# A change to a kernel

A Trainium2 kernel in raw Bass. Each change is traced through the code before it is run; then its result is given, and at the end why.

## The inputs

From the reference program:

~~~python
D_MODEL = 1024
BATCH = 1
SEQ = 256
DEPTH = 2
HEAD_DIM = 64
N_HEADS = D_MODEL // HEAD_DIM
A_HEADS = N_HEADS // 2
A_BRANCHES = ((128, 1), (512, 4), (2048, 16))
B_HEADS = N_HEADS - A_HEADS
B_Q_RANK = D_MODEL // 4
IDX_HEADS = 8
IDX_DIM = 32
TOPK_MAX = 256
C_HEADS = N_HEADS
C_KV_HEADS = C_HEADS // 8
C_WINDOW = 128
D_FF = 2816
NUM_BUCKETS = 32
MAX_DISTANCE = 2048
BLOCK = 128
EPS = 1e-6
N_EVEN = (DEPTH + 1) // 2
N_ODD = DEPTH // 2
A_W = A_HEADS * HEAD_DIM
B_W = B_HEADS * HEAD_DIM
EVEN_SIZES = (A_W, A_W, A_W, B_Q_RANK, B_W, B_W, IDX_DIM, IDX_HEADS)
EVEN_IN = sum(EVEN_SIZES)
ODD_SIZES = (C_HEADS * HEAD_DIM, C_KV_HEADS * HEAD_DIM, C_KV_HEADS * HEAD_DIM)
ODD_IN = sum(ODD_SIZES)
F32 = jnp.float32
GRID_W = 64
CTX_LEN = 256
NA_HEADS = 6
NA_WIN_R = 8
NA_WIN_C = 16
SG_GROUPS = 4
SG_CHUNK = 128
GQA_Q_HEADS = 6
GQA_KV_HEADS = 2
Q_BLOCK = 128
ROPE_THETA = 10000.0
D_A = NA_HEADS * HEAD_DIM
D_B = SG_GROUPS * HEAD_DIM
D_C = GQA_Q_HEADS * HEAD_DIM
def setup_inputs(seed=0):
    out = dict(first_inputs(seed))
    for name, value in second_inputs(seed + 1).items():
        if name != "x":
            out[name + "_2"] = value
    return out
def setup_inputs(seed=0):
    import zlib
    import numpy as np
    out = dict(_drawn_inputs(seed))
    spreads = {}
    factors = {'final_g': 2.779,
     'hyb_cq_g': 3.558,
     'swa_sinks': 4.459,
     'b_mod_2': 3.31,
     'rpb_2': 8.0,
     'b_s_2': 8.0,
     'g_sgu_2': 8.0,
     'g_q_2': 8.0,
     'g_k_2': 8.0,
     'g_out_2': 8.0}
    for name, (base, spread) in spreads.items():
        noise = np.random.default_rng([zlib.crc32(name.encode()), seed]).standard_normal(out[name].shape)
        drawn = base * np.exp(spread * noise) if base else spread * noise
        out[name] = jnp.asarray(drawn.astype(out[name].dtype))
    for name, factor in factors.items():
        out[name] = (out[name] * factor).astype(out[name].dtype)
    return out
~~~

## The kernel

This version passes the check below. Parts that the changes do not touch are left out, as marked.

~~~python
import math
from contextlib import ExitStack
import numpy as np
import concourse.bass as bass
from concourse import mybir
F32 = mybir.dt.float32
F32R = mybir.dt.float32r
ALU = mybir.AluOpType
ACT = mybir.ActivationFunctionType
AX = mybir.AxisListType
P = 128
D = 1024
KT = D // P
S = 256
FF = 2816
FB = FF // P
HD = 64
# ... lines 18 to 20 left out
NEG = -1.0e30
TAKEN = -3.0e38
TOPK = 64
UC = 384
UNIT = KT * UC
RING = 4
SPLIT = 4
CHUNKS = 3 * FB
# ... lines 29 to 37 left out
NVEC = _at
# ... lines 39 to 46 left out
NCONST = _at
# ... lines 48 to 90 left out
    def take(self, name, n):
        base = self.n.get(name, 0)
        self.n[name] = base + n
        return base
def tiles_cols(n):
    return -(-n // UC)
def build_program(nc, a):
    with ExitStack() as ctx:
        def sb(name, shape):
            return ctx.enter_context(nc.sbuf_tensor(name, shape, F32))
        def sb_r(name, shape):
            return ctx.enter_context(nc.sbuf_tensor(name, shape, F32R))
        def bank(name):
            return ctx.enter_context(nc.psum_tensor(name, [P, 512], F32))
        sems = {}
        def sem(name):
# ... lines 107 to 133 stand in the diff
        NLO = sb_r("normed_lo", [P, KT, S])
        GHI = [sb_r(f"hidden_hi{i}", [P, S]) for i in range(2)]
# ... lines 136 to 141 left out
        TB = flat[0:32, 384:400]
        ROW = flat[0:16, 512:896]
# ... lines 144 to 149 stand in the diff
        def cst(name, n=None):
            return con[:, CONST[name]:CONST[name] + (n or dict(CONST_PARTS)[name])]
# ... lines 152 to 160 left out
        LNS = small[:, 128:160].rearrange("p (t n) -> p t n", t=4)
# ... lines 162 to 164 left out
        SEL = SC[:, 5120:5632].rearrange("p (i s) -> p i s", i=2)
        SCORE = SC[:, 5632:6144].rearrange("p (i s) -> p i s", i=2)
# ... lines 167 to 170 left out
        NAB = BT[:, 0:12, :].rearrange("p (i h) s -> p i h s", i=2)
# ... lines 172 to 178 left out
        cnt = Count()
        stages = []
# ... lines 181 to 185 left out
        def by_tensor(n):
            base = cnt.take("unit_used", n)
            free.extend(("unit_used", base + j + 1) for j in range(n))
# ... lines 189 to 195 stand in the diff
                      rstd=cnt.take("rstd", len(groups)))
            if st["ln"]:
# ... lines 198 to 214 stand in the diff
                      split=cnt.take("w_split", CHUNKS), n_hi=cnt.take("n_hi", KT), n_split=cnt.take("n_split", KT),
                      act=cnt.take("hidden", FB), g_hi=cnt.take("hidden_hi", FB), exp=cnt.take("ffn_exp", FB), gated=cnt.take("gated", FB),
                      scaled=cnt.take("alpha", KT if resid else 0), res=cnt.take("resid", 8))
            free.extend(("w_split", st["split"] + at_down(d) + 1) for d in range(FB))
            if rms:
# ... lines 220 to 231 stand in the diff
            for j, job in enumerate(jobs):
                last[job["unit"]] = j
            for j, job in enumerate(jobs):
                job["slot"] = base + job["unit"]
                job["last"] = last[job["unit"]] == j
                job["done"] = ("unit_used", used + job["unit"] + 1) if job["last"] else \
                    ("proj", cnt.take("proj", 1) + 1)
                e = job["evac"]
                name = "resid" if e[0] == "resid" else {"act": "evac_act", "dve": "evac_dve"}[job["eng"]]
# ... lines 241 to 247 stand in the diff
            st = dict(kind=kind, **kw)
            for name, n in sizes.items():
# ... lines 250 to 252 left out
        def alternate(jobs):
            for j, job in enumerate(jobs):
                job.setdefault("eng", "act" if j % 2 == 0 else "dve")
            return jobs
        def in_block(b, tok=0, n=S):
            return lambda b_, t=tok: X[:, b_, t:t + n]
        def xs(tok):
            return lambda b: X[:, b, tok:tok + S]
        def ns(tok):
# ... lines 262 to 277 stand in the diff
            if mods is not None:
                kw.update(mods=mods, mod_unit=add_units("mod_units", 16 * mods, 16), mod_used=by_tensor(16),
                          mod_row=cnt.take("mod_row", 16), mod_sum=cnt.take("mod_sum", 1),
                          mod=cnt.take("mod", 1))
# ... lines 282 to 293 left out
        for layer in range(2):
# ... lines 295 to 300 left out
            if layer == 0:
# ... lines 302 to 314 left out
                for i in range(2):
                    jobs.append(token_job(7, 0, 128, i, VTE[:, i, 896:1024]))
                jobs.append(feature_job(7, 128, 32, PJE[0:32, 20, :], False))
# ... lines 318 to 324 stand in the diff
                jobs = [feature_job(0, b * P, P, PJE[:, 12 + b, :], True, src=cq, kts=2, kstep=512)
                        for b in range(4)]
# ... lines 327 to 333 left out
                for j in range(8):
                    mix = j < 4
                    pairs.append(dict(q=(lambda i, j=j: PJE[:, (j if j < 4 else 8 + j), i * P:(i + 1) * P]),
                                      k=(lambda h, i, j=j: PJE[:, 4 + j, 0:(i + 1) * P]),
                                      v=(lambda h, s, j=j: VTE[:, s, (2 * j + h) * HD:(2 * j + h + 1) * HD]),
# ... lines 339 to 346 stand in the diff
                    jobs.append(feature_job(b // 3, (b % 3) * P, P, PJE[:, b, :], True))
# ... lines 348 to 354 stand in the diff
                                      k=(lambda h, i: PJE[:, 8, 0:(i + 1) * P]),
                                      v=(lambda h, s: VTE[:, s, h * HD:(h + 1) * HD]),
                                      bias=(lambda h, i, j=j: BT[:, 8 * h + j, (1 - i) * P:2 * P]),
# ... lines 358 to 365 stand in the diff
        r = norm("rms", [range(KT)], xs(0), xs(0), lambda b: v("final_g", b), None, [],
                 each=blocks_of(r))
        x_now, c_now = r, ("load_ctx", 16)
        def modv(layer, which, stream):
            return lambda b: MOD[:, layer, which * 8 + b, stream:stream + 1]
        na_att = []
        for layer in range(2):
# ... lines 373 to 382 stand in the diff
                tok = streams[0] * S
# ... lines 384 to 400 left out
            for b in range(3):
# ... lines 402 to 408 stand in the diff
                                    g_mm=T // P, g_out=2 * (T // P)), layer=layer, T=T, ready=w)
# ... lines 410 to 428 left out
            if both:
# ... lines 430 to 434 left out
                for j in range(3):
                    pairs.append(dict(q=(lambda i, j=j: PJ[:, 8 + j, S + i * P:S + (i + 1) * P]),
                                      k=(lambda h, i: PJ[:, 11, S:2 * S]),
                                      v=(lambda h, s: VT[:, 2 + s, 384 + h * HD:384 + (h + 1) * HD]),
                                      bias=None, keys=lambda i: 2, sel=False, sink=None, dst=N[:, 5 + j, S:2 * S]))
            at = attention(pairs, ready=[("r_out", rp["r_out"] + len(items))], bias_ready=(f"bias{2 + layer}", 1))
            na_att.append(at)
            done = [("att_out", at["att_out"] + len(pairs)), ("g_out", gt["g_out"] + 2 * (T // P))]
            merged = []
# ... lines 444 to 452 stand in the diff
                q = norm("ln", [range(KT)], xs(t), xs(t), ln("ln1_g"), ln("ln1_b"), [r], ns(t), each=each)
                q = norm("ln", [range(KT)], xs(t), ns(t), modv(layer, 4, which), modv(layer, 3, which), [],
                         ns(t), each=blocks_of(q))
                q = ffn(("ffn2_units", layer * FB), t, [q], modv(layer, 5, which),
                        ahead=early if which == 0 else None)
# ... lines 458 to 463 left out
        landed = [sem(f"unit_landed{i}") for i in range(RING)]
        def unit_slot(n):
            return ring[n % RING]
        def wait_all(eng, pairs):
            for name, value in pairs:
                eng.wait_ge(sem(name), value)
# ... lines 470 to 574 left out
        def _(pe):
# ... lines 576 to 590 left out
            def ffn_stage(st):
# ... lines 592 to 619 left out
                if st["rms"]:
# ... lines 621 to 623 left out
                    last.then_inc(sem("ss"), 1)
# ... lines 625 to 627 left out
                with pe.Fori(0, trips) as i:
                    def turning(value, per):
                        return i * (RING * per) + value
                    for j in range(RING):
# ... lines 632 to 648 stand in the diff
                            else w[:, 1024 + k * 256 + job["off"] - 1024:1024 + k * 256 + job["off"] - 1024 + job["m"]]
                        lhs, rhs = (job["src"](k), cols) if job["tm"] else (cols, job["src"](k))
                        last = mm(acc[j % 4][0:job["m"], 0:job["n"]], lhs, rhs, start=k == 0,
                                  stop=k == job["kts"] - 1, skip_group_check=True)
                    last.then_inc(sem("unit_used" if job["last"] else "proj"), 1)
            def index_stage(st):
                wait_all(pe, st["ready"])
# ... lines 656 to 690 left out
                        pe.wait_ge(sem("att_out"), st["att_out"] + n - 1)
# ... lines 692 to 719 left out
                        last.then_inc(sem("unit_used"), 1)
# ... lines 721 to 733 left out
            def gate_stage(st):
# ... lines 735 to 737 left out
                for tb in range(T // P):
# ... lines 739 to 744 left out
                    last.then_inc(sem("g_mm"), 1)
            def rope_stage(st):
                for n, (b, s) in enumerate(st["items"]):
                    pe.wait_ge(sem("r_sq"), st["r_sq"] + n + 1)
                    if n >= 4:
                        pe.wait_ge(sem("r_rs"), st["r_rs"] + n - 3)
                    mm(head_bank[n % 4][:, 0:S], cst("halves"), SQ[:, n, :], start=True,
                       stop=True, skip_group_check=True).then_inc(sem("r_ss"), 1)
                for n in range(4):
# ... lines 754 to 766 stand in the diff
                    bias_rows()
        @block.scalar
        def _(act):
            fn = nc.scalar.activation
            steps = [0]
            def link(ins):
                steps[0] += 1
                ins.then_inc(sem("act_step"), 1)
                act.wait_ge(sem("act_step"), steps[0])
            def norm_stage(st):
                wait_all(act, st["ready"])
                n = 0
                for g, blocks in enumerate(st["groups"]):
                    for b in blocks:
                        if st["each"] and not st["ln"]:
                            wait_all(act, st["each"][n:n + 1])
                        if st["ln"]:
                            act.wait_ge(sem("cen"), st["cen"] + n + 1)
                            src = st["centred"](b)
                        else:
                            src = st["src"](b)
                        fn(SQ[:, n, :], src, ACT.Square).then_inc(sem("sq"), 1)
# ... lines 789 to 794 stand in the diff
                        act.wait_ge(sem("rms_out"), st["rstd_free"])
                    link(fn(RS[:, g, :], sum_bank[g][:, 0:S], ACT.Ln,
                            bias=eps, scale=1.0 / (len(blocks) * P)))
                    fn(RS[:, g, :], RS[:, g, :], ACT.Exp, scale=-0.5).then_inc(sem("rstd"), 1)
# ... lines 799 to 806 stand in the diff
                n = st["unit"] + u
                act.wait_ge(landed[n % RING], wait(16 * (n // RING + 1), 16 / RING))
                if at >= SPLIT:
                    act.wait_ge(sem("chunk_used"), wait(st["chunk"] + at - SPLIT + 1, 3))
                fn(WHI[at % SPLIT][:, :], unit_slot(n)[:, third * D:(third + 1) * D], ACT.Copy).then_inc(
                    sem("w_hi"), 1)
# ... lines 813 to 821 stand in the diff
                    wait_all(act, st["ready"])
                    if st["each"]:
                        wait_all(act, st["each"][0:1])
                    if not st["ahead"]:
                        ffn_ahead(st)
                    for k in range(KT):
                        if st["each"]:
                            wait_all(act, st["each"][k:k + 1])
                        fn(NHI[:, k, :], X[:, k, tok:tok + S], ACT.Identity, scale=st["rms"](k)).then_inc(
                            sem("n_hi"), 1)
# ... lines 832 to 835 left out
                        act.wait_ge(sem(st["ready"][0][0]), st["ready"][0][1] - KT + k + 1)
                        fn(NHI[:, k, :], N[:, k, tok:tok + S], ACT.Copy).then_inc(sem("n_hi"), 1)
# ... lines 838 to 842 left out
                    fn(RS[:, 0, :], RS[:, 0, :], ACT.Exp, scale=-0.5).then_inc(sem("rstd"), 1)
# ... lines 844 to 866 left out
                        hidden(d, True, turning)
# ... lines 868 to 878 stand in the diff
                for n in range(16):
                    i = n // 8
# ... lines 881 to 883 left out
                    fn(RELU[n % 2][:, 0:(i + 1) * P], acc[n % 2][:, 0:(i + 1) * P], ACT.Relu).then_inc(
# ... lines 885 to 918 left out
                    act.wait_ge(sem("unit_used"), st["mod_used"] + u + 1)
# ... lines 920 to 930 left out
            def gate_piece(proj_st, c):
                st = proj_st["gate"]
                chunks = gate_chunks(st)
                if c == 0:
                    wait_all(act, proj_st["gate_in"])
                if c < len(chunks):
                    if c >= 2:
                        act.wait_ge(sem("g_z"), st["g_z"] + c - 1)
                    fn(gate_tmp(c), chunks[c], ACT.Square).then_inc(sem("g_sq"), 1)
                    act.wait_ge(sem("g_w"), st["g_w"] + c + 1)
                    fn(gate_tmp(c), gate_tmp(c), ACT.Exp, scale=-GELU_C).then_inc(sem("g_e"), 1)
# ... lines 942 to 948 stand in the diff
                for n, (b, s) in enumerate(st["items"]):
                    fn(SQ[:, n, :], PJ[:, b, s * S:(s + 1) * S], ACT.Square).then_inc(sem("r_sq"), 1)
                for n, (b, s) in enumerate(st["items"]):
                    act.wait_ge(sem("r_ss"), st["r_ss"] + n + 1)
                    link(fn(SQ[:, n, :], head_bank[n % 4][:, 0:S], ACT.Ln, bias=eps,
                            scale=1.0 / HD))
                    fn(SQ[:, n, :], SQ[:, n, :], ACT.Exp, scale=-0.5).then_inc(sem("r_rs"), 1)
            act.dma_start(vec[:, :], a["vec"]).then_inc(sem("load_con"), 16)
            act.dma_start(con[:, :], a["con"]).then_inc(sem("load_con"), 16)
            nc.scalar.preload_act_table_set("natural_log_exp_and_others")
            act.wait_ge(sem("setup"), 1)
# ... lines 960 to 966 stand in the diff
        def _(dve):
            ve = nc.vector
            steps = [0]
            def link(ins):
                steps[0] += 1
                ins.then_inc(sem("dve_step"), 1)
                dve.wait_ge(sem("dve_step"), steps[0])
# ... lines 974 to 979 left out
            def norm_stage(st):
                if st["ln"]:
                    wait_all(dve, st["ready"])
                    dve.wait_ge(sem("mean"), st["mean"] + 1)
                    for b in range(st["nb"]):
                        ve.scalar_tensor_tensor(out=st["centred"](b), in0=mean_bank[:, 0:S], scalar=-1.0 / (st["nb"] * P),
# ... lines 986 to 991 stand in the diff
                    for b in blocks:
                        src = st["centred"](b) if st["ln"] else st["src"](b)
                        dst = st["centred"](b) if st["ln"] else st["dst"](b)
                        ve.scalar_tensor_tensor(out=dst, in0=src, scalar=st["gain"](b), in1=RS[:, g, :],
# ... lines 996 to 1001 stand in the diff
                n = st["unit"] + u
                dve.wait_ge(sem("w_hi"), wait(st["hi"] + at + 1, 3))
                ve.tensor_tensor(WLO[at % SPLIT][:, :], unit_slot(n)[:, third * D:(third + 1) * D],
                                 WHI[at % SPLIT][:, :].bitcast(F32), ALU.subtract).then_inc(sem("w_split"), 1)
# ... lines 1006 to 1013 stand in the diff
                    ffn_ahead(st)
                for k in range(KT):
                    dve.wait_ge(sem("n_hi"), st["n_hi"] + k + 1)
                    if st["rms"]:
                        ve.scalar_tensor_tensor(out=NLO[:, k, :], in0=X[:, k, tok:tok + S], scalar=st["rms"](k),
                                                in1=NHI[:, k, :].bitcast(F32), op0=ALU.mult,
                                                op1=ALU.subtract).then_inc(sem("n_split"), 1)
# ... lines 1021 to 1028 left out
                    dve.wait_ge(sem("rstd"), st["rstd"] + 1)
# ... lines 1030 to 1070 left out
            def residual(x, y, gain, post, value):
                if post:
                    ve.tensor_scalar(x, x, ALPHA, None, ALU.mult).then_inc(sem("alpha"), 1)
                    dve.wait_ge(sem("alpha"), value)
# ... lines 1075 to 1085 stand in the diff
                        residual(job["dst"], acc[j % 4][:, 0:S], 1.0 if gain is None else gain, gain is not None,
                                 job.get("scaled"))
# ... lines 1088 to 1095 stand in the diff
                    dve.wait_ge(sem("wx_t"), st["wx_t"] + i + 1)
                    ve.tensor_copy(WX[:, i, :], acc[2 + i][:, 0:8]).then_inc(sem("wx"), 1)
# ... lines 1098 to 1171 left out
                    ve.tensor_copy(pairs[n]["dst"], stat[n % 2][:, 0:S]).then_inc(sem("att_out"), 1)
# ... lines 1173 to 1189 left out
                    ve.tensor_scalar(m[:, 32:40, :], m[:, 32:40, :], 1.0, None, ALU.add).then_inc(sem("mod"), 1)
            def gate_piece(proj_st, c):
                st = proj_st["gate"]
                T = st["T"]
                chunks = gate_chunks(st)
                if c == 0:
                    wait_all(dve, proj_st["gate_in"])
                if c < len(chunks):
                    z, t = chunks[c], gate_tmp(c)
                    dve.wait_ge(sem("g_sq"), st["g_sq"] + c + 1)
                    link(ve.tensor_scalar(t, t, 0.044715, 1.0, ALU.mult, ALU.add))
                    ve.tensor_tensor(t, t, z, ALU.mult).then_inc(sem("g_w"), 1)
                    dve.wait_ge(sem("g_e"), st["g_e"] + c + 1)
                    link(ve.tensor_scalar(t, t, 1.0, None, ALU.add))
                    link(ve.reciprocal(t, t))
                    ve.tensor_tensor(z, z, t, ALU.mult).then_inc(sem("g_z"), 1)
                    dve.wait_ge(sem("g_z"), st["g_z"] + c + 1)
                    return
                for tb in range(T // P):
                    z = ZV[:, tb, :]
                    link(ve.tensor_reduce(LNS[:, tb, 0:1], z, AX.X, ALU.add))
                    link(ve.tensor_scalar(LNS[:, tb, 1:2], LNS[:, tb, 0:1], -1.0 / 256, None, ALU.mult))
                    ve.tensor_scalar(z, z, LNS[:, tb, 1:2], None, ALU.add).then_inc(sem("zc"), 1)
                for tb in range(T // P):
                    dve.wait_ge(sem("zr"), st["zr"] + tb + 1)
                    ve.tensor_scalar(ZV[:, tb, :], ZV[:, tb, :], LNS[:, tb, 4:5], None, ALU.mult).then_inc(
                        sem("zn"), 1)
# ... lines 1217 to 1268 left out
            link(ve.memset(CS[:, :, :], 0.0))
            ve.tensor_tensor(CS[:, :, 0:2], CTMP.rearrange("p (s k) -> p k s", s=2),
# ... lines 1271 to 1277 stand in the diff
                    bias_rows()
def column_units(w):
# ... lines 1280 to 1336 left out
~~~

## The check

Each version is built for the chip and then run in the instruction-level simulator with its race detector on. The run must end, and the outputs must be finite and agree with the reference within bounds. A version can fail by a data race, a semaphore race, a deadlock, NaN or inf, wrong values, a read of memory that it has not written, or a refusal by the build. The simulator fills memory that was never written with NaN and refuses most reads of bytes that still belong to an earlier tile. The race detector takes semaphore waits and drains, with what follows from them, as order. Queue order serves between TensorE's matmuls and transposes, except in the row-tile case below; on another engine it does not order a compute instruction's write after an earlier compute instruction's read, whatever the distance. It also counts as data races, when nothing orders them, two engines on one PSUM bank and 32-partition quadrant, reads included; two matmuls from different row tiles of one tiling mode into one bank and quadrant; and two Pool instructions in which different Q7 cores both read or both write the same 16 partitions, the cores being counted from each operand's start partition. A wait on an engine's compute instruction covers its earlier compute instructions. Most reads of SBUF or PSUM bytes last written under another tensor's name are refused, padding included.

## Change 1, to the kernel above

~~~diff
--- before.py
+++ after.py
@@ -107,27 +107,35 @@
             if name not in sems:
                 sems[name] = ctx.enter_context(nc.semaphore(name))
             return sems[name]
-        X = sb("resid", [P, KT, 2 * S])
-        N = sb("normed", [P, KT, 2 * S])
-        ring = [sb(f"unit{i}", [P, UNIT]) for i in range(RING)]
-        SQ = sb("squares", [P, KT, S])
-        RS = sb("rstd", [P, 3, S])
-        BT = sb("bias", [P, 16, 256])
-        vec = sb("vec", [P, NVEC])
-        con = sb("con", [P, NCONST])
-        WS = sb("gate_w", [P, 2, 4, P])
-        BS = sb("gate_b", [P, 2, 2, P])
-        MOD = sb("mod", [P, 2, 48, 2])
-        ROWS = sb("mod_rows", [P, UC])
-        CS = sb("cond_silu", [P, KT, 32])
-        small = sb("small", [P, 256])
+        fixed_buffers = [("resid", [P, KT, 2 * S])] + [("normed", [P, KT, 2 * S])] + [
+            (f"unit{i}", [P, UNIT]) for i in range(RING)] + [
+            ("squares", [P, KT * S]), ("spare_hi", [P, D]), ("rstd", [P, 3, S]), ("bias", [P, 16, 256]),
+            ("vec", [P, NVEC]), ("con", [P, NCONST]), ("gate_w", [P, 2, 4, P]), ("gate_b", [P, 2, 2, P]),
+            ("mod", [P, 2, 48, 2]), ("mod_rows", [P, UC]), ("cond_silu", [P, KT, 32]), ("small", [P, 256])]
+        mixer_buffers = [("scratch", [P, 6144]), ("proj", [P, 12, 2 * S]), ("values", [P, 4, 512]),
+                         ("gate_v", [P, 4, 256])]
+        with ExitStack() as second_names:
+            R = {name: second_names.enter_context(nc.sbuf_tensor(name + "_short", shape, F32R))
+                 for name, shape in fixed_buffers + mixer_buffers}
+        B = {name: sb(name, shape) for name, shape in fixed_buffers}
+        X = B["resid"]
+        N = B["normed"]
+        ring = [B[f"unit{i}"] for i in range(RING)]
+        ring_short = [R[f"unit{i}"] for i in range(RING)]
+        SQ = B["squares"][:, :].rearrange("p (k s) -> p k s", k=KT)
+        RS = B["rstd"]
+        BT = B["bias"]
+        vec, con, small = B["vec"], B["con"], B["small"]
+        WS, BS = B["gate_w"], B["gate_b"]
+        MOD = B["mod"]
+        ROWS = B["mod_rows"]
+        CS = B["cond_silu"]
         with ExitStack() as mixers:
-            def mixer_sb(name, shape):
-                return mixers.enter_context(nc.sbuf_tensor(name, shape, F32))
-            SC = mixer_sb("scratch", [P, 6144])
-            PJ = mixer_sb("proj", [P, 12, 2 * S])
-            VT = mixer_sb("values", [P, 4, 512])
-            ZV = mixer_sb("gate_v", [P, 4, 256])
+            B.update((name, mixers.enter_context(nc.sbuf_tensor(name, shape, F32))) for name, shape in mixer_buffers)
+            SC = B["scratch"]
+            PJ = B["proj"]
+            VT = B["values"]
+            ZV = B["gate_v"]
         WHI = [sb_r(f"w_hi{i}", [P, D]) for i in range(SPLIT)]
         WLO = [sb_r(f"w_lo{i}", [P, D]) for i in range(SPLIT)]
         NHI = sb_r("normed_hi", [P, KT, S])
@@ -144,6 +152,18 @@
         acc = [bank(f"acc{i}") for i in range(4)]
         up = [bank(f"up{i}") for i in range(2)]
         stat = [bank(f"stat{i}") for i in range(2)]
+        def chunk_of(ap):
+            return ap.rearrange("p (k c) -> p k c", k=KT)
+        spare, sq_short, sc_short = R["spare_hi"][:, :], R["squares"], R["scratch"]
+        w_first = [spare, sc_short[:, 0:D], sq_short[:, 0:D], sq_short[:, D:2 * D]]
+        w_second = [spare, R["bias"][:, 12:16, :].rearrange("p h s -> p (h s)"), sq_short[:, 0:D],
+                    sq_short[:, D:2 * D]]
+        w_out = [sc_short[:, 2 * D:3 * D], sc_short[:, 3 * D:4 * D]] + [
+            R["proj"][:, i:i + 2, :].rearrange("p b t -> p (b t)") for i in (0, 2)]
+        n_in = sc_short[:, 2 * D:6 * D].rearrange("p (k t) -> p k t", k=KT)
+        n_out = R["proj"][:, 4:12, :]
+        n_out_x = R["values"][:, :, :].rearrange("p i (u t) -> p (i u) t", u=2)
+        N_LO = R["normed"][:, :, :]
         mean_bank = up[0]
         sum_bank = [stat[0], stat[1], up[1]]
         head_bank = [up[0], up[1], stat[0], stat[1]]
@@ -189,7 +209,7 @@
             return base
         def src_wait(*pairs):
             return list(pairs)
-        def norm(kind, groups, src, dst, gain, shift, ready, centred=None, each=None):
+        def norm(kind, groups, src, dst, gain, shift, ready, centred=None, each=None, low=None):
             nb = sum(len(g) for g in groups)
             st = dict(kind="norm", ln=kind == "ln", groups=groups, src=src, dst=dst, gain=gain, shift=shift,
                       ready=ready, each=each, centred=centred, nb=nb, sq=cnt.take("sq", nb), ss=cnt.take("ss", len(groups)),
@@ -198,17 +218,18 @@
                 st["mean"] = cnt.take("mean", 1)
                 st["cen"] = cnt.take("cen", nb)
                 st["scaled"] = cnt.take("scaled", nb)
+            st["low"] = low
+            if low:
+                st["n_low"] = cnt.take("n_low", nb)
             st["out_sem"] = "ln_out" if st["ln"] else "rms_out"
             st["out"] = cnt.take(st["out_sem"], nb)
             st["rstd_free"] = cnt.n["rms_out"] - (0 if st["ln"] else nb) if "rms_out" in cnt.n else 0
             stages.append(st)
+            if low:
+                return ("n_low", st["n_low"] + nb)
             return (st["out_sem"], st["out"] + nb)
         def blocks_of(r):
             return [(r[0], r[1] - KT + b + 1) for b in range(KT)]
-        def split_early(ready):
-            st = dict(kind="early", ready=[ready])
-            stages.append(st)
-            return st
         def ffn(units, tok, ready, resid, rms=None, each=None, ahead=None):
             st = dict(kind="ffn", tok=tok, ready=ready, resid=resid, rms=rms, each=each, ahead=ahead, unit=add_units(*units, FB),
                       chunk=cnt.take("chunk_used", CHUNKS), hi=cnt.take("w_hi", CHUNKS),
@@ -220,12 +241,12 @@
                 st.update(sq=cnt.take("sq", KT), ss=cnt.take("ss", 1), rstd=cnt.take("rstd", 1),
                           scaled_a=cnt.take("scaled_a", FB))
             if ahead:
-                ahead["ffn"] = st
+                ahead["early"] = st
             elif not rms:
                 stages[-1]["next_ffn"] = st
             stages.append(st)
             return ("resid", st["res"] + 8)
-        def proj(jobs, units, ready):
+        def proj(jobs, units, ready, weights=None, n_hi=None, split=(), low=None):
             base = add_units(*units)
             used = by_tensor(units[2])
             last = {}
@@ -241,7 +262,34 @@
                 job["out"] = (name, cnt.take(name, 1) + 1)
                 if e[0] == "resid" and e[1] is not None:
                     job["scaled"] = cnt.take("alpha", 1) + 1
-            st = dict(kind="proj", jobs=jobs, ready=ready)
+            st = dict(kind="proj", jobs=jobs, ready=ready, weights=weights, n_hi=n_hi)
+            if weights:
+                st["chunks"], reader = [], {}
+                for j, job in enumerate(jobs):
+                    first = job["unit"] * 3 + job["off"] // P
+                    job["chunks"] = range(first, first + (job["n"] // P if job["tm"] else 1))
+                    for c in job["chunks"]:
+                        if c not in reader:
+                            assert c == len(st["chunks"])
+                            st["chunks"].append((job["slot"], c % 3))
+                        reader[c] = j
+                st["reader"] = reader
+                st["w_cols_hi"] = cnt.take("w_cols_hi", len(reader))
+                st["w_cols"] = cnt.take("w_cols", len(reader))
+                st["blocks"], st["n_low"] = [], {}
+                for tok, each in split:
+                    for k in range(KT):
+                        st["blocks"].append((tok, k, each[k] if each else None))
+                st["n_high_base"] = cnt.take("n_high", len(st["blocks"]))
+                st["n_low_base"] = cnt.take("n_low", len(st["blocks"]))
+                for n, (tok, k, _) in enumerate(st["blocks"]):
+                    st["n_low"][tok, k] = st["n_low_base"] + n + 1
+                for tok, r_ in (low or {}).items():
+                    for k in range(KT):
+                        st["n_low"][tok, k] = r_[1] - KT + k + 1
+                st["begun"] = stages[-1]["kind"] == "norm"
+                if st["begun"]:
+                    stages[-1]["next_proj"] = st
             stages.append(st)
             return [(n, max(j["out"][1] for j in jobs if j["out"][0] == n)) for n in {j["out"][0] for j in jobs}]
         def other(kind, sizes, **kw):
@@ -262,16 +310,16 @@
             return lambda b: N[:, b, tok:tok + S]
         def feature_job(unit, off, m, dst, q, n=S, tok=0, src=None, kts=KT, kstep=UC):
             return dict(unit=unit, off=off, m=m, kts=kts, kstep=kstep, tm=False, n=n, dst=dst,
-                        src=src or (lambda k: N[:, k, tok:tok + n]), evac=("q" if q else "copy",))
+                        src=src, span=(tok, n), evac=("q" if q else "copy",))
         def token_job(unit, off, n, tile, dst):
             return dict(unit=unit, off=off, m=P, kts=KT, kstep=UC, tm=True, n=n, dst=dst,
-                        src=lambda k: N[:, k, tile * P:(tile + 1) * P], evac=("copy",))
+                        span=(tile * P, P), evac=("copy",))
         def out_jobs(toks, gain):
             jobs = []
             for b in range(KT):
                 for t in toks:
                     jobs.append(dict(unit=b // 3, off=(b % 3) * P, m=P, kts=KT, kstep=UC, tm=False, n=S,
-                                     dst=X[:, b, t:t + S], src=lambda k, t=t: N[:, k, t:t + S],
+                                     dst=X[:, b, t:t + S], span=(t, S),
                                      evac=("resid", gain(b, t)), eng="dve", tok=t))
             return jobs
         def attention(pairs, mods=None, **kw):
@@ -318,7 +366,7 @@
                 wx = feature_job(7, 160, 8, PJE[0:8, 21, :], False)
                 wx["evac"] = ("reverse", IDX_SCALE)
                 jobs.append(wx)
-                w = proj(alternate(jobs), ("even_units", 0, 8), [r])
+                w = proj(alternate(jobs), ("even_units", 0, 8), [], w_first, n_in, [(0, blocks_of(r))])
                 r = norm("rms", [range(2)], lambda b: PJE[:, 16 + b, :], lambda b: PJE[:, 18 + b, :],
                          lambda b: v("cq_g", b), None, w)
                 cq = lambda k: PJE[:, 18 + k, :]
@@ -339,8 +387,9 @@
                                       bias=(lambda h, i, j=j: BT[:, 2 * j + h, (1 - i) * P:2 * P]),
                                       keys=lambda i: i + 1, sel=not mix, sink=None, dst=N[:, j, 0:S]))
                 at = attention(pairs, mods=0, ready=[("top", st["top"] + 1)] + w, bias_ready=("bias0", 2))
-                early = split_early(("att_out", at["att_out"] + 8))
-                r = proj(out_jobs([0], lambda b, t: None), ("even_units", 9, 3), [("att_out", at["att_out"] + 8), ("mod", at["mod"] + 1)])[0]
+                r = proj(out_jobs([0], lambda b, t: None), ("even_units", 9, 3),
+                         [("att_out", at["att_out"] + 8), ("mod", at["mod"] + 1)], w_out, n_out_x, [(0, None)])[0]
+                early = stages[-1]
             else:
                 jobs = []
                 for b in range(8):
@@ -348,7 +397,7 @@
                 jobs.append(feature_job(2, 256, P, PJE[:, 8, :], False))
                 for i in range(2):
                     jobs.append(token_job(3, 0, 128, i, VTE[:, i, 0:128]))
-                w = proj(alternate(jobs), ("swa_units", 0, 4), [r])
+                w = proj(alternate(jobs), ("swa_units", 0, 4), [], w_first, n_in, [(0, blocks_of(r))])
                 pairs = []
                 for j in range(8):
                     pairs.append(dict(q=(lambda i, j=j: PJE[:, j, i * P:(i + 1) * P]),
@@ -358,8 +407,9 @@
                                       keys=lambda i: i + 1, sel=False,
                                       sink=(lambda h, j=j: sinks[:, 8 * h + j:8 * h + j + 1]), dst=N[:, j, 0:S]))
                 at = attention(pairs, mods=1, ready=w, bias_ready=("bias1", 1))
-                early = split_early(("att_out", at["att_out"] + 8))
-                r = proj(out_jobs([0], lambda b, t: None), ("swa_units", 4, 3), [("att_out", at["att_out"] + 8), ("mod", at["mod"] + 1)])[0]
+                r = proj(out_jobs([0], lambda b, t: None), ("swa_units", 4, 3),
+                         [("att_out", at["att_out"] + 8), ("mod", at["mod"] + 1)], w_out, n_out_x, [(0, None)])[0]
+                early = stages[-1]
             first_att = at if layer == 0 else first_att
             second_att = at
             r = ffn(("ffn_units", (2 * layer + 1) * FB), 0, [], None, rms=ng(2), each=blocks_of(r), ahead=early)
@@ -373,10 +423,14 @@
             both = layer == 0
             toks = [0, S] if both else [0]
             T = len(toks) * S
-            rx = norm("ln", [range(KT)], xs(0), ns(0), modv(layer, 1, 0), modv(layer, 0, 0),
-                      [x_now, ("mod", 2)], ns(0), each=blocks_of(x_now))
-            rc = norm("ln", [range(KT)], xs(S), ns(S), modv(layer, 1, 1), modv(layer, 0, 1), [c_now], ns(S),
-                      each=[c_now] * KT)
+            def n_hi(tok):
+                return lambda b: n_in[:, b, tok:tok + S]
+            def n_lo(tok):
+                return lambda b: N_LO[:, b, tok:tok + S]
+            rx = norm("ln", [range(KT)], xs(0), n_hi(0), modv(layer, 1, 0), modv(layer, 0, 0),
+                      [x_now, ("mod", 2)], ns(0), each=blocks_of(x_now), low=n_lo(0))
+            rc = norm("ln", [range(KT)], xs(S), n_hi(S), modv(layer, 1, 1), modv(layer, 0, 1), [c_now], ns(S),
+                      each=[c_now] * KT, low=n_lo(S))
             jobs = []
             def feats(unit, off, blk, q, streams):
                 n = len(streams) * S
@@ -402,7 +456,7 @@
                 feats(4, b * P, 3 + b, False, all_)
             for i in range(4):
                 jobs.append(token_job(5, 0, 384, i, VT[:, i, 0:384]))
-            w = proj(alternate(jobs), ("mix2_units", layer * 9, 6), [rx, rc])
+            w = proj(alternate(jobs), ("mix2_units", layer * 9, 6), [], w_second, n_in, low={0: rx, S: rc})
             nchunk = T // S * 2
             beside = stages[-1]
             gt = other("gate", dict(g_sq=nchunk, g_w=nchunk, g_e=nchunk, g_z=nchunk, zc=T // P, zr=T // P, zn=T // P,
@@ -444,9 +498,10 @@
             for t in toks:
                 merged.append(norm("rms", [range(3), range(3, 5), range(5, 8)], ns(t), ns(t),
                                    lambda b, layer=layer: v("g_out", layer * 8 + b), None, done))
-            early = split_early(done[0])
             jobs = out_jobs(toks, lambda b, t, layer=layer: modv(layer, 2, t // S)(b))
-            r = proj(jobs, ("mix2_units", layer * 9 + 6, 3), merged)[0]
+            r = proj(jobs, ("mix2_units", layer * 9 + 6, 3), [], w_out, n_out,
+                     [(t, blocks_of(m)) for t, m in zip(toks, merged)])[0]
+            early = stages[-1]
             for which, t in enumerate(toks):
                 ln = lambda name, layer=layer: (lambda b: v(name, layer * 8 + b))
                 each = [j["out"] for j in jobs if j["tok"] == t]
@@ -632,17 +687,42 @@
                         both(2 + j, turning)
                         ffn_down(at_down(1 + j), 1 + j, False, turning)
                 ffn_down(at_down(FB - 1), FB - 1, False, fixed)
+            def short_job(st, j, job, done_blocks):
+                start, length = job["span"]
+                pe.wait_ge(sem("w_cols"), st["w_cols"] + job["chunks"][-1] + 1)
+                w = chunk_of(ring_short[job["slot"] % RING][:, :])
+                for n, c in enumerate(job["chunks"]):
+                    hi = chunk_of(st["weights"][c % 4])
+                    off = job["off"] % P if not job["tm"] else 0
+                    width = P if job["tm"] else job["m"]
+                    lo_at = (c % 3) * P + off
+                    out = acc[j % 4][0:job["m"], n * P:(n + 1) * P] if job["tm"] else acc[j % 4][0:job["m"], 0:job["n"]]
+                    for k in range(KT):
+                        for tok in (0, S):
+                            if start < tok + S and start + length > tok and (tok, k) not in done_blocks:
+                                done_blocks.add((tok, k))
+                                pe.wait_ge(sem("n_low"), st["n_low"][tok, k])
+                        w_hi, w_lo = hi[:, k, off:off + width], w[:, k, lo_at:lo_at + width]
+                        n_hi, n_lo = st["n_hi"][:, k, start:start + length], N_LO[:, k, start:start + length]
+                        for p, (w_, n_) in enumerate(((w_hi, n_hi), (w_hi, n_lo), (w_lo, n_hi))):
+                            lhs, rhs = (n_, w_) if job["tm"] else (w_, n_)
+                            last = mm(out, lhs, rhs, start=n == 0 and k == 0 and p == 0,
+                                      stop=k == KT - 1 and p == 2, skip_group_check=True)
+                return last
             def proj_stage(st):
                 wait_all(pe, st["ready"])
                 jobs = st["jobs"]
-                seen = set()
+                seen, done_blocks = set(), set()
                 for j, job in enumerate(jobs):
-                    if job["slot"] not in seen:
+                    if not st["weights"] and job["slot"] not in seen:
                         seen.add(job["slot"])
                         pe.wait_ge(landed[job["slot"] % RING], 16 * (job["slot"] // RING + 1))
                     if j >= 4:
                         pe.wait_ge(sem(jobs[j - 4]["out"][0]), jobs[j - 4]["out"][1])
                     w = unit_slot(job["slot"])
+                    if st["weights"]:
+                        short_job(st, j, job, done_blocks).then_inc(sem("unit_used" if job["last"] else "proj"), 1)
+                        continue
                     for k in range(job["kts"]):
                         cols = w[:, k * job["kstep"] + job["off"]:k * job["kstep"] + job["off"] +
                                  (job["n"] if job["tm"] else job["m"])] if job["off"] < 1024 or job["kts"] == KT \
@@ -754,13 +834,11 @@
                     pe.wait_ge(sem("r_y"), st["r_y"] + n + 1)
                     mm(acc[n][:, 0:S], cst("swap"), SC[:, n * S:(n + 1) * S],
                        start=True, stop=True, skip_group_check=True).then_inc(sem("r_rot"), 1)
-            def early_stage(st):
-                pass
             def bias_rows():
                 pe.wait_ge(sem("load_oh"), 32)
                 mm(stat[1][0:16, 0:384], TB, OH, start=True, stop=True).then_inc(sem("rows"), 1)
             run = dict(norm=norm_stage, ffn=ffn_stage, proj=proj_stage, index=index_stage, attn=attn_stage,
-                       gate=gate_stage, rope=rope_stage, early=early_stage)
+                       gate=gate_stage, rope=rope_stage)
             for n, st in enumerate(stages):
                 run[st["kind"]](st)
                 if n == 0:
@@ -789,6 +867,9 @@
                         n += 1
                 if "next_ffn" in st:
                     ffn_ahead(st["next_ffn"])
+                if "next_proj" in st:
+                    for c in range(2):
+                        round_cols(st["next_proj"], c)
                 for g, blocks in enumerate(st["groups"]):
                     act.wait_ge(sem("ss"), st["ss"] + g + 1)
                     if g == 0 and st["rstd_free"] > 0:
@@ -799,8 +880,7 @@
                 if st["ln"]:
                     for b in range(st["nb"]):
                         act.wait_ge(sem("scaled"), st["scaled"] + b + 1)
-                        fn(st["dst"](b), st["centred"](b), ACT.Identity,
-                           bias=st["shift"](b)).then_inc(sem("ln_out"), 1)
+                        fn(st["dst"](b), st["centred"](b), ACT.Identity, bias=st["shift"](b)).then_inc(sem("ln_out"), 1)
             def fixed(value, per):
                 return value
             def round_chunk(st, at, u, third, wait):
@@ -813,9 +893,16 @@
             def ffn_ahead(st):
                 round_chunk(st, 0, 0, 0, fixed)
                 round_chunk(st, 1, 0, 1, fixed)
-            def early_stage(st):
-                wait_all(act, st["ready"])
-                ffn_ahead(st["ffn"])
+            def round_cols(st, c):
+                slot, third = st["chunks"][c]
+                if third == 0 or c == 0:
+                    act.wait_ge(landed[slot % RING], 16 * (slot // RING + 1))
+                if c >= 4:
+                    done = st["jobs"][st["reader"][c - 4]]["done"]
+                    act.wait_ge(sem(done[0]), done[1])
+                fn(chunk_of(st["weights"][c % 4]),
+                   chunk_of(unit_slot(slot)[:, :])[:, :, third * P:(third + 1) * P], ACT.Copy).then_inc(
+                    sem("w_cols_hi"), 1)
             def ffn_stage(st):
                 tok = st["tok"]
                 if st["rms"]:
@@ -868,11 +955,28 @@
                 for d in (FB - 2, FB - 1):
                     hidden(d, False, fixed)
             def proj_stage(st):
+                chunks = len(st["chunks"]) if st["weights"] else 0
+                if chunks:
+                    wait_all(act, st["ready"])
+                    for c in range(2 if st["begun"] else 0, 2):
+                        round_cols(st, c)
+                    for tok, k, written in st["blocks"]:
+                        if written:
+                            act.wait_ge(sem(written[0]), written[1])
+                        fn(st["n_hi"][:, k, tok:tok + S], N[:, k, tok:tok + S], ACT.Copy).then_inc(
+                            sem("n_high"), 1)
+                    for c in range(2, 4):
+                        round_cols(st, c)
+                    if "early" in st:
+                        ffn_ahead(st["early"])
                 for j, job in enumerate(st["jobs"]):
                     if job["eng"] == "act":
                         act.wait_ge(sem(job["done"][0]), job["done"][1])
                         evacuate(act, j, job, lambda d, s, f: fn(d, s, ACT.Copy, scale=f)).then_inc(
                             sem("evac_act"), 1)
+                    for c in range(4, chunks):
+                        if st["reader"][c - 4] == j:
+                            round_cols(st, c)
                     if j in st.get("pieces", ()):
                         gate_piece(st, st["pieces"][j])
             def index_stage(st):
@@ -942,7 +1046,7 @@
                     return
                 for tb in range(st["T"] // P):
                     act.wait_ge(sem("zc"), st["zc"] + tb + 1)
-                    link(fn(SC[:, 2048 + tb * 256:2304 + tb * 256], ZV[:, tb, :], ACT.Square, accum_out=LNS[:, tb, 2:3]))
+                    link(fn(SC[:, 1024 + tb * 256:1280 + tb * 256], ZV[:, tb, :], ACT.Square, accum_out=LNS[:, tb, 2:3]))
                     link(fn(LNS[:, tb, 3:4], LNS[:, tb, 2:3], ACT.Ln, bias=eps, scale=1.0 / 256))
                     fn(LNS[:, tb, 4:5], LNS[:, tb, 3:4], ACT.Exp, scale=-0.5).then_inc(sem("zr"), 1)
             def rope_stage(st):
@@ -960,7 +1064,7 @@
             act.wait_ge(sem("load_con"), 32)
             fn(CTMP, vec[:, VEC["cond"]:VEC["cond"] + 16], ACT.Exp, scale=-1.0).then_inc(sem("cond_exp"), 1)
             run = dict(norm=norm_stage, ffn=ffn_stage, proj=proj_stage, index=index_stage, attn=attn_stage,
-                       gate=gate_stage, rope=rope_stage, early=early_stage)
+                       gate=gate_stage, rope=rope_stage)
             for st in stages:
                 run[st["kind"]](st)
         @block.vector
@@ -986,6 +1090,9 @@
                                                 in1=st["src"](b), op0=ALU.mult, op1=ALU.add).then_inc(sem("cen"), 1)
                 if "next_ffn" in st:
                     ffn_ahead(st["next_ffn"])
+                if "next_proj" in st:
+                    for c in range(2):
+                        rest_cols(st["next_proj"], c)
                 n = 0
                 for g, blocks in enumerate(st["groups"]):
                     dve.wait_ge(sem("rstd"), st["rstd"] + g + 1)
@@ -996,6 +1103,19 @@
                                                 op0=ALU.mult, op1=ALU.mult).then_inc(
                             sem("scaled" if st["ln"] else "rms_out"), 1)
                         n += 1
+                if st["low"]:
+                    for b in range(st["nb"]):
+                        dve.wait_ge(sem("ln_out"), st["out"] + b + 1)
+                        ve.scalar_tensor_tensor(out=st["low"](b), in0=st["centred"](b), scalar=st["shift"](b),
+                                                in1=st["dst"](b).bitcast(F32), op0=ALU.add, op1=ALU.subtract).then_inc(
+                            sem("n_low"), 1)
+            def rest_cols(st, c):
+                slot, third = st["chunks"][c]
+                raw = chunk_of(unit_slot(slot)[:, :])[:, :, third * P:(third + 1) * P]
+                dve.wait_ge(sem("w_cols_hi"), st["w_cols_hi"] + c + 1)
+                low = chunk_of(ring_short[slot % RING][:, :])[:, :, third * P:(third + 1) * P]
+                ve.tensor_tensor(low, raw, chunk_of(st["weights"][c % 4].bitcast(F32)), ALU.subtract).then_inc(
+                    sem("w_cols"), 1)
             def fixed(value, per):
                 return value
             def rest_chunk(st, at, u, third, wait, last):
@@ -1006,8 +1126,6 @@
             def ffn_ahead(st):
                 rest_chunk(st, 0, 0, 0, fixed, False)
                 rest_chunk(st, 1, 0, 1, fixed, False)
-            def early_stage(st):
-                ffn_ahead(st["ffn"])
             def ffn_stage(st):
                 tok = st["tok"]
                 if st["rms"] and not st["ahead"]:
@@ -1075,11 +1193,27 @@
                 ve.scalar_tensor_tensor(out=x, in0=y, scalar=gain, in1=x, op0=ALU.mult, op1=ALU.add).then_inc(
                     sem("resid"), 1)
             def proj_stage(st):
+                chunks = len(st["chunks"]) if st["weights"] else 0
+                if chunks:
+                    for c in range(2 if st["begun"] else 0, 2):
+                        rest_cols(st, c)
+                    for n, (tok, k, _) in enumerate(st["blocks"]):
+                        dve.wait_ge(sem("n_high"), st["n_high_base"] + n + 1)
+                        ve.tensor_tensor(N_LO[:, k, tok:tok + S], N[:, k, tok:tok + S],
+                                         st["n_hi"][:, k, tok:tok + S].bitcast(F32), ALU.subtract).then_inc(sem("n_low"), 1)
+                    for c in range(2, 4):
+                        rest_cols(st, c)
+                    if "early" in st:
+                        ffn_ahead(st["early"])
                 for j, job in enumerate(st["jobs"]):
-                    if job["eng"] != "dve":
-                        if j in st.get("pieces", ()):
-                            gate_piece(st, st["pieces"][j])
-                        continue
+                    if job["eng"] == "dve":
+                        take_out(j, job)
+                    for c in range(4, chunks):
+                        if st["reader"][c - 4] == j:
+                            rest_cols(st, c)
+                    if j in st.get("pieces", ()):
+                        gate_piece(st, st["pieces"][j])
+            def take_out(j, job):
                     dve.wait_ge(sem(job["done"][0]), job["done"][1])
                     if job["evac"][0] == "resid":
                         gain = job["evac"][1]
@@ -1088,8 +1222,6 @@
                     else:
                         evacuate(dve, j, job, lambda d, s, f: ve.tensor_scalar(d, s, f, None, ALU.mult)).then_inc(
                             sem("evac_dve"), 1)
-                    if j in st.get("pieces", ()):
-                        gate_piece(st, st["pieces"][j])
             def index_stage(st):
                 wait_all(dve, st["ready"])
                 for i in range(2):
@@ -1271,7 +1403,7 @@
                              vec[:, VEC["cond"]:VEC["cond"] + 16].rearrange("p (s k) -> p k s", s=2),
                              ALU.mult).then_inc(sem("cond"), 1)
             run = dict(norm=norm_stage, ffn=ffn_stage, proj=proj_stage, index=index_stage, attn=attn_stage,
-                       gate=gate_stage, rope=rope_stage, early=early_stage)
+                       gate=gate_stage, rope=rope_stage)
             for n, st in enumerate(stages):
                 run[st["kind"]](st)
                 if n == 0:
~~~

### Trace

**Step 1. Hunks in order.**
1. Allocation: every fixed buffer and mixer buffer is named twice, once as F32R `*_short` (`R`, released) and once as F32 (`B`). `spare_hi` is new, and `squares` becomes flat.
2. Views: `w_first`, `w_second`, `w_out` (four 1024-column buffers each), `n_in`, `n_out`, `n_out_x`, `N_LO`.
3. `norm` gains `low` and the semaphore `n_low`. `split_early` goes.
4. `ffn` sets `ahead["early"]`. `proj` gains chunks, `reader`, and the semaphores `w_cols_hi`, `w_cols`, `n_high`, `n_low`.
5. Jobs lose `src` and gain `span`. Five proj calls use the split, some with `ready=[]`.
6. PE: `short_job`, three F32R products. `early_stage` goes from three engines.
7. ACT: `round_cols`, rounding of N, gate square moved to SC 1024.
8. DVE: `rest_cols`, the low part of N, `take_out`.

**Step 2. Do the two names cover the same bytes?** `R` is allocated from `fixed_buffers + mixer_buffers`, then left. `B` follows in the same order and shapes, then the mixers. Stack release gives equal addresses. Growth is `spare_hi`, 4096 B. The printed fixed buffers come to 124160 B and the mixers to 61440 B, 185600 B together; `vec` and `con` have widths in left-out lines, so no full total can be formed.

**Step 3. The overlay after the mixers.** Mixer-relative bytes: scratch 0–24576, proj 24576–49152, values 49152–57344. WHI[0..3] take 0–16384, WLO[0..3] 16384–32768, NHI 32768–40960, NLO 40960–49152, GHI 49152–51200. So `w_out[0], w_out[1]` (scratch 2048:4096) equal WHI[2], WHI[3]. `w_out[2], w_out[3]` equal WLO[2], WLO[3]. `n_out` equals NHI+NLO, and `n_out_x` lies over values.

Does `ffn_ahead` inside the out projection hit them? It writes chunks 0 and 1: WHI[0..1] = scratch 0:2048 and WLO[0..1] = scratch 4096:6144. These are disjoint from all of `w_out`, `n_out` and `n_out_x`.

Can the rms ffn write NHI after `each[0]` while PE still multiplies? That path uses `n_out_x`, which NHI does not touch. Chunk 2 follows the loop that waits `each[7]`, the last residual. The other ffn rounds N only after an ln norm whose ready is the last residual.

**Step 4. Chunk rotation.** Out projection, two streams: 16 jobs, chunk c = b, `reader[c] = 2c+1`. ACT rounds 0..3, then c=4 after `done` of job 1, c=5 after job 3, c=7 after job 7. DVE does `rest_cols` c after its `w_cols_hi` count. PE job 8 needs `w_cols` base+5 and the output of job 4; both come from work that only needs jobs up to 4. No cycle. A wait on job `done` also covers DVE's read of the old high part, since PE had waited `w_cols`.

A middle case: the `mix2` token job on unit 5 reads chunks 15, 16, 17, in buffers 3, 0, 1, released by readers of 11, 12, 13, all earlier jobs. Unit 7 of the even projection: chunk 21 (token), chunk 22 for offsets 128 and 160; `off % P` gives 0 and 32, `lo_at` 128 and 160. These agree with the unit's columns.

**Step 5. Ring bytes.** `rest_cols` reads raw `unit` and writes the same elements under `unit_short`; PE reads only the short name. ACT's read of that third precedes through `w_cols_hi`. The other thirds keep the DMA's name until their turn. The unit is released by PE's last job. The ffn unit after three out-projection units takes the fourth ring slot, so `ffn_ahead` need not wait for this projection's units.

**Step 6. PSUM.** A token job of 384 columns has `start=n == 0 and k == 0 and p == 0`. The Trainium skill's PSUM page states that a first matmul clears the bits of the whole bank on the quadrants written. Columns 128:384 thus overwrite at their first product and add afterwards. The later `stop` flags have no effect. Bank reuse goes by `jobs[j - 4]["out"]`. For the first four jobs `ready=[]` drops a wait, but PE waits `w_cols` and `n_low`, which come from DVE after its earlier residuals or attention copies.

**Step 7. The normed input.** In `rx`, ACT writes `n_in` (scratch 2048:6144, old WHI[2..3] and WLO[0..1]). In layer 1 the context ffn precedes, and `x_now` does not cover it. Can PE still be reading? ACT writes after `scaled`, after `rstd`, after `ss`, and PE raises `ss` after the ffn's matmuls in program order. Closed. Then DVE waits `ln_out`, computes centred + shift − high into `N_LO` over centred, elementwise in place. PE waits `n_low[tok, k]`: r−KT+k+1 is the right count for k=0 and k=7.

For the split path, ACT waits `rms_out` or the ready list, raises `n_high`, and DVE overwrites N. N is next written by attention and gate, or by an rms norm, under the B name before it is read, and ln norms write centred first.

**Step 8. The early rounding in norms.** With `w_first`, `next_proj` writes chunk 0 to spare and chunk 1 to scratch 0:1024 (WHI[0]) before the `ss` wait. The squares of all eight blocks come first, and those inputs exist only after the ffn's residuals; the call's `each` is on a left-out line. In the `mix2` projection with `w_second`, chunk 1 goes to bias 12:16, outside NAB's 0:12 and past the swa attention. With `w_first` and `w_second`, buffers 2 and 3 are `squares`, written in `proj_stage` after ACT has waited `ss`, so PE has read the squares.

**Step 9. Gate and rope beside chunks.** The gate square moves to SC 1024:2048, clear of `n_in`; `gate_tmp` is on a left-out line, but ACT waits `zc` first. Rope: ACT writes `SQ[:, n, :]` with no wait at its head, while chunk 15 sits in `squares` 1024:2048 until the last token job. Is PE finished? If the last gate piece stands at the last job, DVE's `zc` follows `take_out` of that job and closes it. The pieces map and ACT's gate stage are left out, so no failure can be shown from the printed lines, though the doubt remains.

**Step 10. Operand legality.** Both matmul operands are F32R in all three products, written by ACT or DVE into F32R names. DVE reads the high part through `bitcast(F32)` with its other input F32. The engines use SBUF only here. The `take_out` body is indented consistently, and every stage kind left in `run` has a function.

**Step 11. Weighing.** No fault is shown. The riskiest access is rope's write of `squares` while chunks use it; the visible line nearest to closing it is `act.wait_ge(sem("zc"), st["zc"] + tb + 1)`, with the pieces map unseen. For the overlay, `ss` and `each` close the order. The forecast is a pass, with a data race at rope as the main alternative.

Verdict before the run: it passes the check (chance of passing: 66 in 100).

### Result

The version failed with a data race.

~~~text
RaceCondition: Single-core race (core 0)
WRITE(squares) without proper synchronization with prior op READ(squares_short) which is PE instruction #9255, but this WRITE is only synchronized with PE instructions through #9253.
Prior Instruction I-6367 :  PE Matmult out=[dt.float32@acc3_set:[[512, 128], [1, 128]]] in=[dt.float32r@squares_short_set+1024:[[2048, 128], [1, 128]], dt.float32r@normed_short_set+384:[[4096, 128], [1, 128]]] start_tensor_calc=False stop_tensor_calc=False tile_size=(128, 128) tile_position=(0, 0) 
Current Instruction I-12505 : ACT Activation out=[dt.float32@squares_set+1024:[[2048, 128], [1, 256]]] in=[dt.float32@proj_set+4352:[[6144, 128], [1, 256]], 0, 1, 0] func=ActivationFunctionType.Square  update:S[r_sq]++1
~~~

## Trying a fix

Step 9 found this: the WRITE at squares+1024 is rope's `SQ[:, 4, :]`, and PE #9255 reads chunk 15 for the last token job (`normed_short` +384, acc3). ACT's order ends at #9253; ACT's projection must end by awaiting that job's `done`.

~~~diff
--- before.py
+++ after.py
@@ -980,4 +980,7 @@
                     if j in st.get("pieces", ()):
                         gate_piece(st, st["pieces"][j])
+                if chunks:
+                    done = st["jobs"][-1]["done"]
+                    act.wait_ge(sem(done[0]), done[1])
             def index_stage(st):
                 for n in range(16):
~~~

PE raises the last job's `unit_used` after its final product, so every later ACT write follows all reads of the split buffers. No cycle appears: ACT has already issued every rounding, evacuation and gate piece that PE or DVE needs for that job. No count or space changes. The remaining risk is a later race, or a read under the wrong name, that this stop hid in the stages behind rope. Chance of passing: 77 in 100.

The patched version passed the check.

The pass bears out that ACT lacked order behind the last job; the patched version was not run on a chip. The patch cures the race but adds more order than needed: the wait closes every projection that passes `weights`, six printed calls. After the two out projections that an rms ffn follows, ACT gives up rounding the next ffn's input beside PE's last jobs, which `each[k:k + 1]` allowed. A narrower patch, not run, would keep the wait only for the projection before rope.

## Why change 1 failed

The check's text sets the rule: waits and drains must order ACT's write after PE's read. Before the change, projections read weights from the ring, and PE's printed reads of `squares`, those in rope, were covered by ACT's `r_ss` waits. A chip is exposed too: the Trainium skill's architecture page calls unsynchronised access a real hazard. Wrong values there: not run.

The trace in hindsight. Step 9 reached the right pair of accesses. It then let `zc` cover that job if the last gate piece stands at the last job, left that condition open, and step 11 called that wait the "visible line nearest to closing it". No printed line places a piece there, and the message shows that the order is missing. An unproved cover was counted towards a pass.

The printed `proj_stage` on ACT gives no other cover: its job loop waits for a job's `done` only under `if job["eng"] == "act"`, and `round_cols` never waits for the readers of the last four chunks, 14 to 17. That leaves `gate_piece`, whose places are not printed, and ACT's gate stage, which is left out. The step had DVE's `take_out` evacuate the last job, but did not draw from it that ACT has no wait of its own on that job. The patched version gives ACT that wait.

The byte totals of step 2, the overlay of step 3 and the chunk numbers of step 4 recount correctly. Step 1's "Jobs lose `src`" is true of the token and out jobs only: `feature_job` still sets it.

To carry over. When a scratch buffer becomes a matmul operand, take its next writer on each engine and find the wait or drain that, by itself or through a chain, orders the write after the last matmul reading the buffer, including jobs whose results another engine evacuates. A cover that is only supposed is not yet shown.
